# A change to a kernel

A Trainium2 kernel in raw Bass. Each change is traced through the code before it is run; then its result is given, and at the end why.

## The inputs

From the reference program:

~~~python
D_MODEL = 1024
BATCH = 1
SEQ = 512
DEPTH = 1
HEAD_DIM = 64
ROPE_THETA = 10000.0
NORM_EPS = 1e-6
NEG_INF = -1e30
DIFF_HEADS = 4
DIFF_V_DIM = 2 * HEAD_DIM
DIFF_WIDTH = DIFF_HEADS * DIFF_V_DIM
Q_BLOCK = 128
NSA_HEADS = 8
NSA_KV_GROUPS = 2
NSA_HEADS_PER_GROUP = NSA_HEADS // NSA_KV_GROUPS
NSA_WIDTH = NSA_HEADS * HEAD_DIM
KV_COLS = NSA_KV_GROUPS * HEAD_DIM
CMP_BLOCK = 32
CMP_STRIDE = 16
CMP_HIDDEN = 4 * HEAD_DIM
SLC_BLOCK = 64
SLC_TOPK = 16
WINDOW = 512
NSA_Q_BLOCK = 64
N_BRANCHES = 3
MIX_WIDTH = DIFF_WIDTH + NSA_WIDTH
IN_COLS = 2 * DIFF_HEADS * 2 * HEAD_DIM + DIFF_WIDTH + NSA_WIDTH + 6 * KV_COLS + NSA_HEADS * N_BRANCHES
D_FF = ((8 * D_MODEL + 3 * 256 - 1) // (3 * 256)) * 256
DEPTH_2 = 2
N_EVEN = (DEPTH_2 + 1) // 2
N_ODD = DEPTH_2 // 2
D_CONV_A = D_MODEL // 2
N_FOX_HEADS = (D_MODEL // 2) // HEAD_DIM
D_FOX = N_FOX_HEADS * HEAD_DIM
SHORT_CONV_WIDTH = 3
CONFORMER_CONV_WIDTH = 31
BLOCK_Q = 128
_FF_RAW = -(-8 * D_MODEL // 3)
OFF_GB = 0
def setup_inputs(seed=0):
    out = dict(first_inputs(seed))
    for name, value in second_inputs(seed + 1).items():
        if name != "x":
            out[name + "_2"] = value
    return out
def setup_inputs(seed=0):
    import zlib
    import numpy as np
    out = dict(_drawn_inputs(seed))
    spreads = {}
    factors = {'lambda_q2': 8.0,
     'k_cmp_pos': 8.0,
     'b_pw1_2': 5.798,
     'b_dw_2': 3.237,
     'ln_b_2': 6.635,
     'b_pw2_2': 3.814}
    for name, (base, spread) in spreads.items():
        noise = np.random.default_rng([zlib.crc32(name.encode()), seed]).standard_normal(out[name].shape)
        drawn = base * np.exp(spread * noise) if base else spread * noise
        out[name] = jnp.asarray(drawn.astype(out[name].dtype))
    for name, factor in factors.items():
        out[name] = (out[name] * factor).astype(out[name].dtype)
    return out
~~~

## The kernel

This version passes the check below. Parts that the changes do not touch are left out, as marked.

~~~python
import math
from contextlib import ExitStack, contextmanager
import numpy as np
import concourse.bass as bass
from concourse import mybir
P = 128
S = 512
D = 1024
KC = D // P
NB = S // P
HD = 64
F = 2816
FC = F // P
CMP_STRIDE, CMP_LEN = 16, 32
NCMP = (S - CMP_LEN) // CMP_STRIDE + 1
# ... lines 16 to 19 left out
UNIT, DOWN_UNIT = 8, FC // 2
SLOTS, RAW = 4, 4
A_STREAM = ["kc", "vc", "vg0", "vg1", "vg2", "nq0", "nq1", "nq2", "ck0", "cv0", "nq3", "ks", "ck1", "cv1", "kw", "dq0", "ck2", "cv2",
            "dq1", "dq2", "ck3", "cv3", "dq3", "dk0", "w2", "dk1", "dk2", "dk3", "dv0", "dv1", "dv2", "dv3"]
A_CHUNK = {**{f"{w}{c}": 4 * j + c for j, w in enumerate(("dq", "dk", "dv", "nq")) for c in range(4)},
# ... lines 25 to 33 left out
CMP = 32
WOVEN = [f"{w}{c}" for c in range(1, 4) for w in ("gc", "xa", "gb")]
B_ORDER = ["f", "gc0", "xa0", "gb0", "v0", "v1", "v2", "v3"] + [f"{w}{c}" for c in range(4) for w in "qk"] + WOVEN
B_CHUNK = {**{f"{w}{c}": 4 * j + c for j, w in enumerate(("gb", "gc", "xa", "q", "k", "v")) for c in range(4)}, "f": 24}
# ... lines 38 to 47 left out
SEGMENTS = [(UNIT, A_UNITS + KC + 2 * FC), (DOWN_UNIT, 2 * KC),
            (UNIT, len(B_ORDER) + KC + 2 * FC), (DOWN_UNIT, 2 * KC),
            (UNIT, len(CONFORMER) + KC + 2 * FC), (DOWN_UNIT, 2 * KC)]
# ... lines 51 to 74 left out
class Count:
    def __init__(self):
        self.base, self.reg, self.per = {}, None, {}
    def now(self, name, more=0):
        value = self.base.get(name, 0) + more
        return self.reg * self.per[name] + value if self.reg is not None and name in self.per else value
    def take(self, name, n=1):
        self.base[name] = self.base.get(name, 0) + n
        return self.now(name)
# ... lines 84 to 112 left out
FOX_ROUNDS = [r for c in (0, 2) for r in ([(c, 3)], [(c, 0), (c, 2)], [(c + 1, 3)], [(c + 1, 0), (c + 1, 2)], [(c, 1), (c + 1, 1)])]
# ... lines 114 to 126 left out
def of_half(k):
    return slice((k // KC) * H, (k // KC + 1) * H)
def two_blocks(nc, xt, cols_in, tabs_in, angles_in, w8, w11, decay_rows, out):
    ctx = ExitStack()
    with ctx:
        def sb(name, shape, dt=F32, where=None):
            return (where or ctx).enter_context(nc.sbuf_tensor(name, shape, dt))
        def sem(name):
            return ctx.enter_context(nc.semaphore(name))
# ... lines 136 to 139 left out
        raw = sb("raw", [P, RAW, DOWN_UNIT * P])
        w_hi = sb("w_hi", [P, SLOTS, DOWN_UNIT * P], F32R)
        w_lo = sb("w_lo", [P, SLOTS, DOWN_UNIT * P], F32R)
# ... lines 143 to 201 left out
        y_conv = sb("y_conv", [P, 4, S], F32, region)
        padded = sb("padded", [P, S + 2], F32, region)
        read = ExitStack()
        decay = sb("decay", [P, 8, S], F32, read)
        read.close()
        fox_parts = sb("fox_parts", [P, 4, 2, S], F32R, region)
        fox_hi, fox_lo = fox_parts[:, :, 0, :], fox_parts[:, :, 1, :]
        e_fox = sb("e_fox", [P, 2, 4, S], F32, region)
        t_fox = sb("t_fox", [P, 2, 2, S], F32, region)
        neg_max_b = sb("neg_max_b", [P, 32], F32, region)
        row_sum_b = sb("row_sum_b", [P, 32], F32, region)
        inv_sum_b = sb("inv_sum_b", [P, 32], F32, region)
        region.close()
        region = ExitStack()
        forget = sb("forget", [8, 5, S], F32, region)
        region.close()
        region = ExitStack()
        glu = sb("glu", [P, KC, S + TAPS - 1], F32, region)
        y_dw = sb("y_dw", [P, KC, S], F32, region)
        op_hi = sb("op_hi", [P, len(CONV_PE), 2, OP], F32R, region)
        op_lo = sb("op_lo", [P, len(CONV_PE), 2, OP], F32R, region)
        glu_lo = sb("glu_lo", [P, 2, S], F32R, region)
        square_sum = sb("square_sum", [P, S], F32, region)
        ln_mean = sb("ln_mean", [P, NB], F32, region)
        ln_less = sb("ln_less", [P, NB], F32, region)
        region.close()
        psum = ctx.enter_context(nc.psum_tensor("psum", [P, 8, 512], F32))
        STAT_ROW, STAT_COL = 6, 7
        ident = tabs[:, TAB["ident"]:TAB["ident"] + P]
        weights_landed = [sem(f"weights_landed_{j}") for j in range(RAW)]
# ... lines 232 to 239 stand in the diff
        lam_summed, hid_turned, cmp_scored, cmp_transposed = (
            sem(s) for s in ("lam_summed", "hid_turned", "cmp_scored", "cmp_transposed"))
        pair_scored, pair_transposed, pair_mixed = (
            sem(s) for s in ("pair_scored", "pair_transposed", "pair_mixed"))
        pair_maxed, coef_ready, pair_copied_dve, head_done = (
            sem(s) for s in ("pair_maxed", "coef_ready", "pair_copied_dve", "head_done"))
        later_set = sem("later_set")
        pair_exped, pair_copied_act, second_weighed, weighed, combined = (
            sem(s) for s in ("pair_exped", "pair_copied_act", "second_weighed", "weighed", "combined"))
        fox_scored, fox_transposed, fox_mixed, o_turned = (sem(s) for s in ("fox_scored", "fox_transposed", "fox_mixed", "o_turned"))
        fox_maxed, fox_coef, fox_copied_dve = (sem(s) for s in ("fox_maxed", "fox_coef", "fox_copied_dve"))
        fox_exped, fox_copied_act, fox_weighed, fox_values = (
            sem(s) for s in ("fox_exped", "fox_copied_act", "fox_weighed", "fox_values"))
        sum_added, squares_added = sem("sum_added"), sem("squares_added")
        evacuated, summed, col_scaled, col_ready, row_ready = (
            sem(s) for s in ("evacuated", "summed", "col_scaled", "col_ready", "row_ready"))
        post_scaled, h_low = sem("post_scaled"), sem("h_low")
        rope_parted_cos = sem("rope_parted_cos")
        set_up, rope_parted, rope_added, angles_scaled = (sem(s) for s in ("set_up", "rope_parted", "rope_added", "angles_scaled"))
        tok_turned, tok_placed, tok_low, vc_read, w2_read, pads_set = (
            sem(s) for s in ("tok_turned", "tok_placed", "tok_low", "vc_read", "w2_read", "pads_set"))
        conv_chunk, glu_low, chunk_joined = sem("conv_chunk"), sem("glu_low"), sem("chunk_joined")
        mean_ready, ln_step, mean_taken = sem("mean_ready"), sem("ln_step"), sem("mean_taken")
        hid_low, cmp_step, cmp_weighed = (sem(s) for s in ("hid_low", "cmp_step", "cmp_weighed"))
        coef_step, diff_step = sem("coef_step"), sem("diff_step")
        hidden, hidden_low, mix_step, forget_step, glu_ready, tapped, centred, normed = (
            sem(s) for s in ("hidden", "hidden_low", "mix_step", "forget_step", "glu_ready", "tapped", "centred", "normed"))
        glu_high, op_placed, conv_moved, ln_squared = (sem(s) for s in ("glu_high", "op_placed", "conv_moved", "ln_squared"))
        h_high, squared, rooted, lam_exped, gates_ready = (
            sem(s) for s in ("h_high", "squared", "rooted", "lam_exped", "gates_ready"))
        hid_read = sem("hid_read")
        rope_shifted, tok_high, v_out, hid_silu, hid_high, cmp_exped, cmp_turned = (
            sem(s) for s in ("rope_shifted", "tok_high", "v_out", "hid_silu", "hid_high", "cmp_exped", "cmp_turned"))
        diff_squared, diff_rooted = sem("diff_squared"), sem("diff_rooted")
        silu_ready, hidden_high, forget_act, sigmoid_ready, ln_silu = (
            sem(s) for s in ("silu_ready", "hidden_high", "forget_act", "sigmoid_ready", "ln_silu"))
# ... lines 276 to 283 left out
        def block_tokens(kind, j, halves):
            a, first = divmod(j, 8)
            return tok_parts[:, kind, a, 8 * a + first:8 * a + first + 8 * (64 * halves - 1) + 1:8]
        def pair_query(step, m):
            kind, n, b, i = step
            half, t = slice(HD * m, HD * m + HD), slice(i * P, (i + 1) * P)
            return dqk[half, n, t] if kind == "diff" else nqk[half, n, t]
        def pair_keys(step, m):
            kind, n, b, i = step
            half, t = slice(HD * m, HD * m + HD), slice(0, (i + 1) * P)
# ... lines 294 to 296 left out
        def _(sp):
            sp.dma_start(cols[:], cols_in).then_inc(cols_landed, 16)
            n = Count()
            at = {UNIT: 0, DOWN_UNIT: 0}
            def load(tiles, source, i, j):
                slot = j % RAW
                if n.base.get("units_split", 0) + 1 > RAW:
                    sp.wait_ge(units_split, n.now("units_split", 1 - RAW))
                n.take("units_split")
                sp.dma_start(raw[:, slot, 0:tiles * P], source[i]).then_inc(weights_landed[slot], 16)
            for tiles, count in SEGMENTS:
                source = w8 if tiles == UNIT else w11
                peel = SLOTS if n.base.get("units_split", 0) == 0 else 0
# ... lines 310 to 315 left out
                    sp.dma_start(angles, angles_in).then_inc(tabs_landed, 16)
                times, rest = divmod(count - peel, SLOTS)
                phase = n.base.get("units_split", 0)
                first = at[tiles] + peel
                with n.loop(sp, times, units_split=SLOTS) as i:
                    for j in range(SLOTS):
                        load(tiles, source, i * SLOTS + (first + j), phase + j)
                for j in range(rest):
                    load(tiles, source, first + times * SLOTS + j, phase + j)
                at[tiles] += count
            for k in range(2 * KC):
                if k in FINAL_BY_DVE:
                    sp.wait_ge(x_final, FINAL_BY_DVE.index(k) + 1)
                else:
                    sp.wait_ge(x_ready, 5 * 2 * KC + sum(j not in FINAL_BY_DVE for j in range(k + 1)))
                sp.dma_start(out[:, k % KC, of_half(k)], x[:, k % KC, of_half(k)]).then_inc(stored, 16)
            sp.wait_ge(stored, 16 * 2 * KC)
        @block.gpsimd
        def _(pool):
            n = Count()
            def split(tiles, j):
                slot, w = j % SLOTS, tiles * P
                pool.wait_ge(weights_landed[j % RAW], n.take(f"landed_{j % RAW}", 16))
                if n.base.get("units", 0) >= SLOTS:
                    pool.wait_ge(unit_done, n.now("units", 1 - SLOTS))
                pool.sem_inc(unit_taken, 1)
                nc.gpsimd.tensor_scalar(w_hi[:, slot, 0:w], raw[:, j % RAW, 0:w], 1.0, 1.0, ALU.mult, ALU.mult)\
                    .then_inc(high_split, 1)
                pool.wait_ge(high_split, n.take("units"))
                nc.gpsimd.tensor_tensor(w_lo[:, slot, 0:w], raw[:, j % RAW, 0:w], w_hi[:, slot, 0:w].bitcast(F32),
# ... lines 346 to 358 stand in the diff
                    if k in by_dve:
                        continue
                    pool.wait_ge(post_scaled, n.now("post_scaled"))
                    part = x[:, k % KC, of_half(k)]
                    nc.gpsimd.tensor_tensor(part, part, tmp_half(k), ALU.add).then_inc(x_ready, 1)
            def add_chunk(k):
                c = LN_ORDER[k]
                pool.wait_ge(centred, k + 1)
                nc.gpsimd.tensor_tensor(total[:], (y_dw[:, LN_ORDER[0], :] if k == 1 else total[:]), y_dw[:, c, :], ALU.add)\
                    .then_inc(sum_added, 1)
                pool.wait_ge(ln_squared, k + 1)
                nc.gpsimd.tensor_tensor(square_sum[:], square_sum[:], squares[:, k % 2, :], ALU.add).then_inc(squares_added, 1)
            def weigh_pairs():
                for t, (kind, head, b, i) in enumerate(STEPS):
                    c, w = step_col(t), (i + 1) * P
                    if combined_by_dve(t):
                        continue
                    pool.wait_ge(coef_ready, t + 1)
                    if kind == "diff":
                        nc.gpsimd.tensor_scalar(e_ring[:, 1, t % 4, 0:w], e_ring[:, 1, t % 4, 0:w], coef[:, c:c + 1],
                                                None, ALU.mult).then_inc(second_weighed, 1)
                        pool.wait_ge(second_weighed, n.take("second_weighed"))
                        nc.gpsimd.tensor_tensor(e_ring[:, 0, t % 4, 0:w], e_ring[:, 0, t % 4, 0:w], e_ring[:, 1, t % 4, 0:w],
                                                ALU.add).then_inc(weighed, 1)
                    else:
                        nc.gpsimd.tensor_tensor(e_ring[:, :, t % 4, 0:w], e_ring[:, :, t % 4, 0:w],
                                                coef[:, c:c + 2].unsqueeze(2).to_broadcast([P, 2, w]), ALU.mult).then_inc(weighed, 1)
            def weigh_fox(rounds):
                for r in rounds:
                    if r >= len(FOX_ROUNDS):
                        continue
                    steps = FOX_ROUNDS[r]
                    pool.wait_ge(fox_coef, r + 1)
                    for k, (step, off) in enumerate(zip(steps, places(steps))):
                        part, c, w = slice(off, off + (step[1] + 1) * P), 2 * (steps_upto(FOX_ROUNDS, r) + k), (step[1] + 1) * P
                        ins = nc.gpsimd.tensor_tensor(e_fox[:, :, r % 4, part], e_fox[:, :, r % 4, part],
                                                      inv_sum_b[:, c:c + 2].unsqueeze(2).to_broadcast([P, 2, w]), ALU.mult)
                    ins.then_inc(fox_weighed, 1)
            ends, u = [], 0
            for tiles, count in SEGMENTS:
                cuts = [(at + TOGETHER, add_norm) for at in NORMS_AT[:-1] if u < at + TOGETHER <= u + count]
                if u == 0:
                    cuts.insert(0, (A_UNITS + SLOTS, weigh_pairs))
                if u == NORMS_AT[1]:
                    first = u + len(B_ORDER) - len(WOVEN) + SLOTS
                    cuts[1:1] = [(first + j, lambda rounds=rounds: weigh_fox(rounds)) for j, rounds in enumerate(WOVEN_ROUNDS)]
                if u == CONFORMER_AT:
                    at_norm = cuts.pop(0)
                    sums = [(u + at, lambda k=k: add_chunk(k)) for k, at in SUM_AFTER.items()]
                    cuts = [at_norm] + sums + cuts
                for at, action in cuts:
                    ends.append((tiles, at, action))
                if (cuts or [(None, None)])[-1][0] != u + count:
                    ends.append((tiles, u + count, None))
                u += count
            for tiles, end, action in ends:
                count = end - n.base.get("units", 0)
                peel = SLOTS if n.base.get("units", 0) == 0 else 0
# ... lines 417 to 423 stand in the diff
                per = {f"landed_{j}": 16 * SLOTS // RAW for j in range(RAW)}
                if times:
                    with n.loop(pool, times, units=SLOTS, **per):
                        for j in range(SLOTS):
                            split(tiles, phase + j)
                for j in range(rest):
                    split(tiles, phase + j)
                if action:
                    action()
            add_norm(FINAL_BY_DVE)
        @block.tensor
        def _(pe):
            n = Count()
            def three(out_ap, lhs, rhs, first, last):
                pe.matmul(out_ap, lhs[0], rhs[0], start=first, stop=False)
                pe.matmul(out_ap, lhs[0], rhs[1], start=False, stop=False)
                return pe.matmul(out_ap, lhs[1], rhs[0], start=False, stop=last)
            def next_unit():
                slot = n.base.get("units_split", 0) % SLOTS
                pe.wait_ge(units_split, n.take("units_split"))
                return [lambda t, w=w: w[:, slot, t * P:(t + 1) * P] for w in (w_hi, w_lo)]
            def next_bank():
                g = n.base.get("group", 0)
                if g >= 4:
                    pe.wait_ge(evacuated, n.now("group", -3))
                n.take("group")
                return g % 4
            def feature_unit(h, tiles=UNIT, first=True, last=True, bank=None, width=S, k_wait=None):
                w = next_unit()
                for t in range(tiles):
                    if k_wait is not None:
# ... lines 455 to 484 left out
            def last_unit(h, tiles, banks, first):
                w = next_unit()
                for t in range(tiles):
                    mm = three(psum[:, banks[0], 0:H], [w[0](t), w[1](t)], [part[:, 0:H] for part in h(t)], first and t == 0, t == tiles - 1)
# ... lines 489 to 493 left out
                for t in range(tiles):
                    mm = three(psum[:, banks[1], H:S], [w[0](t), w[1](t)], [part[:, H:S] for part in h(t)], first and t == 0, t == tiles - 1)
# ... lines 496 to 498 left out
            def opening(order, h):
                banks, units = [], []
                for u in range(OPEN):
                    banks.append(next_bank())
                    if u < OPEN - 1:
                        units.append(next_unit())
                start = n.base.get("h_low", 0)
                n.take("h_low", KC)
                def part(u, t):
                    c = order[t]
                    return three(psum[:, banks[u], :], [units[u][0](c), units[u][1](c)], h(c), t == 0, t == KC - 1)
                for t in range(KC - 2):
                    pe.wait_ge(h_low, start + t + 1)
                    for u in range(OPEN - 1):
                        part(u, t)
                    if t == OPENED_LATE:
                        units.append(next_unit())
                    for k in range(t + 1 if t == OPENED_LATE else 0):
                        part(OPEN - 1, k)
                    if t > OPENED_LATE:
                        part(OPEN - 1, t)
                pe.wait_ge(h_low, start + KC)
                for u in range(OPEN):
                    part(u, KC - 2)
                    part(u, KC - 1).then_inc(unit_done, 1)
            def opening_by_halves():
                banks, units = [], []
                for u in range(TOGETHER):
                    banks.append(next_bank())
                    units.append(next_unit())
                start = n.base["h_low"]
                n.take("h_low", 2 * KC)
                for k in range(2 * KC):
                    t = k % KC
                    pe.wait_ge(h_low, start + k + 1)
                    for u in range(TOGETHER):
                        mm = three(psum[:, banks[u], of_half(k)], [units[u][0](t), units[u][1](t)], [h_hi[:, t, of_half(k)], h_lo[:, t, of_half(k)]],
# ... lines 536 to 550 left out
            def w_out(order=tuple(range(KC)), h=h_of):
# ... lines 552 to 555 left out
                last_unit(h, UNIT, banks, True)
            def swiglu():
                opening_by_halves()
                times = (2 * FC - OPEN) // 4
                with n.loop(pe, times, units_split=4, group=4):
# ... lines 561 to 564 left out
                def hidden_of(part):
                    return lambda t: [g_hi[:, part * DOWN_UNIT + t, :], g_lo[:, part * DOWN_UNIT + t, :]]
                for c in range(KC - 1):
                    bank = next_bank()
                    for part in range(2):
                        if c == 0:
                            pe.wait_ge(hidden_low, start + (part + 1) * DOWN_UNIT)
                        feature_unit(hidden_of(part), DOWN_UNIT, part == 0, part == 1, bank)
                banks = [next_bank(), next_bank()]
                w = next_unit()
                for t in range(DOWN_UNIT):
                    for j in range(2):
                        mm = three(psum[:, banks[j], j * H:(j + 1) * H], [w[0](t), w[1](t)], [part[:, j * H:(j + 1) * H] for part in hidden_of(0)(t)],
# ... lines 578 to 583 left out
            def pair_attention(warm, extra):
                pe.wait_ge(rope_added, len(ROPES))
                for t in range(len(STEPS) + PAIR_MIX):
                    if t < len(STEPS):
# ... lines 588 to 590 left out
                        elif t == 1:
# ... lines 592 to 660 left out
            def fox_scores(r, first):
# ... lines 662 to 667 left out
                for k, (step, off) in enumerate(zip(steps, places(steps))):
                    diagonal = slice(off + step[1] * P, off + (step[1] + 1) * P)
                    for m in range(2):
                        pe.matmul(psum[:, fox_bank(first, m), diagonal], ident16[:], causal16[:], start=k == 0, stop=False, skip_group_check=True)
                for step, off in zip(steps, places(steps)):
                    c, i = step
                    for m in range(2):
                        rows = slice(HD * m, HD * m + HD)
# ... lines 676 to 678 left out
            def fox_mix(r):
# ... lines 680 to 683 left out
                for step, off in zip(steps, places(steps)):
# ... lines 685 to 715 left out
            def free_bank(name):
# ... lines 717 to 720 left out
                elif earlier and earlier[-1] in TOKEN_MAJOR:
                    pe.wait_ge(v_out, TOKEN_MAJOR.index(earlier[-1]) + 1)
                elif earlier:
                    pe.wait_ge({"vc": vc_read, "hidden": hid_read, "turned": hid_silu, "w2": w2_read}[earlier[-1]], 1)
                return A_BANK[name]
            def token_tiles(name, tiles_of_unit, width, first_bank=None):
                k = 0
                for u, tiles in enumerate(tiles_of_unit):
                    slot = n.base.get("units_split", 0) % SLOTS
                    pe.wait_ge(units_split, n.take("units_split"))
                    for t in range(tiles):
                        part = slice(t * width, (t + 1) * width)
                        for b in range(NB):
                            if first_bank is not None:
# ... lines 735 to 737 left out
                            block = slice(b * P, (b + 1) * P)
                            mm = three(psum[:, bank, 0:width], [h_hi[:, k, block], h_lo[:, k, block]],
                                       [w_hi[:, slot, part], w_lo[:, slot, part]], k == 0, k == KC - 1)
# ... lines 741 to 744 left out
            def compress(q):
# ... lines 746 to 748 left out
                for kind in range(2):
                    slot = n.base.get("units_split", 0) % SLOTS
                    pe.wait_ge(units_split, n.take("units_split"))
                    for t in range(4):
                        j, part = 4 * q + t, slice(t * 2 * P, (t + 1) * 2 * P)
                        place = slice(kind * 2 * P, (kind + 1) * 2 * P)
                        pe.matmul(psum[:, A_BANK["hidden"], place], block_tokens(kind, j, 2), w_hi[:, slot, part],
                                  start=j == 0 and kind == 0, stop=False, skip_group_check=True)
                        mm = pe.matmul(psum[0:HD, A_BANK["hidden"], place], block_tokens(kind, j, 1), w_lo[:, slot, part],
                                       start=False, stop=j == 15, skip_group_check=True)
                    mm.then_inc(unit_done, 1)
            def turn_hidden():
                pe.wait_ge(hid_read, 1)
                bank = free_bank("turned")
                for m in range(2):
                    for kind in range(2):
                        place = slice(m * P + kind * HD, m * P + (kind + 1) * HD)
                        mm = pe.matmul(psum[:, bank, place], hid_rows[:, kind, m * P:(m + 1) * P], both_halves[:], start=True, stop=True)
                mm.then_inc(hid_turned, 1)
            def second_layer():
# ... lines 769 to 773 left out
                for g in range(2):
                    part = slice((2 + g) * CMP, (2 + g) * CMP + NCMP)
                    for m in range(2):
                        mm = three(psum[0:NCMP, bank, HD + g * HD:2 * HD + g * HD], [hid_hi[:, m, part], hid_lo[:, m, part]],
                                   [w[0](2 + m)[:, 0:HD], w[1](2 + m)[:, 0:HD]], m == 0, m == 1)
                mm.then_inc(unit_done, 1)
            def cmp_scores(i):
                if i == 0:
                    pe.wait_ge(w2_read, 1)
                    pe.wait_ge(rope_added, ROPES.index("nq3") + 1)
                for head in range(8):
                    g = head // 4
                    mm = pe.matmul(psum[:, 6 + g, CMP * (head % 4):CMP * (head % 4) + NCMP],
                                   nqk[HD * g:HD * g + HD, head % 4, i * P:(i + 1) * P],
                                   k_cmp[HD * g:HD * g + HD, g * CMP:g * CMP + NCMP], start=True, stop=True)
                mm.then_inc(cmp_scored, 1)
            def cmp_turn(i):
                pe.wait_ge(cmp_weighed, i + 1)
                if i:
                    pe.wait_ge(cmp_turned, i)
                for g in range(2):
                    mm = pe.transpose(psum[:, 6 if i == NB - 1 else 0, g * P:(g + 1) * P], e_ring[:, 0, i, g * P:(g + 1) * P], ident)
                mm.then_inc(cmp_transposed, 1)
            def feature(name, k_wait=None):
                feature_unit(h_of, bank=free_bank(name), k_wait=k_wait)
            pe.wait_ge(set_up, 1)
            stay_warm(7, 3)
            pe.wait_ge(set_up, 2)
            pe.matmul(psum[:, 4, 0:2], ones[0:HD, :], lam[0:HD, 0:2], start=True, stop=True).then_inc(lam_summed, 1)
            n.take("h_low", KC)
            n.take("units_split", 2)
            for t in range(KC + 3):
                for u, c in ((0, t), (1, t - 3)):
                    if not 0 <= c < KC:
                        continue
# ... lines 809 to 815 stand in the diff
            pe.wait_ge(lam_exped, 1)
            col_stat()
            for k in token_tiles("vg", (3, 3, 2), VG):
                if k == 1:
                    row_stat()
            feature("nq0")
            feature("nq1")
            feature("nq2")
            compress(0)
            feature("nq3")
            feature("ks")
            compress(1)
            feature("kw")
            feature("dq0")
            compress(2)
            feature("dq1")
            feature("dq2")
            compress(3)
            feature("dq3")
            turn_hidden()
            feature("dk0")
            second_layer()
            feature("dk1")
            cmp_scores(0)
            feature("dk2")
            feature("dk3")
            cmp_turn(0)
            cmp_scores(1)
            for k in token_tiles("dv", (2, 2, 2, 2), 4 * P):
                if k in (3, 5):
# ... lines 846 to 903 left out
        def _(act):
            n = Count()
            def copy(out_ap, in_ap, **kw):
                return nc.scalar.activation(out_ap, in_ap, ACT.Copy, **kw)
# ... lines 908 to 914 left out
            def roots(place=slice(0, NB)):
                act.wait_ge(col_scaled, n.take("col_scaled"))
                nc.scalar.activation(root[:, place], variance[:, place], ACT.Sqrt).then_inc(rooted, 1)
            def last_square(k, j, bias):
                kw = dict(bias=col(bias, KC - 1)) if bias else {}
                act.wait_ge(unit_done if j else half_done, NORMS_AT[k] if j else k + 1)
                place, bank = slice(j * H, (j + 1) * H), n.base["evacuated"] % 4
                nc.scalar.activation(squares[:, 1, place], psum[:, bank, place], ACT.Square, **kw).then_inc(squared, 1)
                n.take("evacuated")
            def outputs(m, k, bias=None):
# ... lines 925 to 931 left out
                roots(slice(0, 2))
            def norm(pre, k, bias=None):
                def high(j):
                    act.wait_ge(x_ready, n.take("x_ready"))
                    copy(h_hi[:, j % KC, of_half(j)], x[:, j % KC, of_half(j)], scale=col(pre, j % KC)).then_inc(h_high, 1)
# ... lines 937 to 940 left out
                roots(slice(2, NB))
# ... lines 942 to 950 left out
            def swiglu(m, k):
                def chunk(f):
# ... lines 953 to 956 left out
                    copy(g_hi[:, f, :], squares[:, 1, :]).then_inc(hidden_high, 1)
# ... lines 958 to 963 left out
            def pair_attention(extra):
                for t in range(len(STEPS) + PAIR_MIX + 2):
                    r = t - PAIR_TURN
                    if 0 <= r < len(STEPS):
# ... lines 968 to 971 left out
                        if STEPS[r][0] == "nsa" and STEPS[r][3] in COPIED_BY_ACT:
                            copy(t_ring[:, r % 2, :, 0:w], psum[:, 4:6, 0:w]).then_inc(pair_copied_act, 1)
                        else:
                            copy(t_ring[:, r % 2, 0, 0:w], psum[:, 4 + (r % 2 if STEPS[r][0] == "diff" else 0), 0:w]).then_inc(pair_copied_act, 1)
# ... lines 976 to 983 left out
                    if NSA_FROM <= r < len(STEPS) and STEPS[r][2:] == (2, 0):
                        head = STEPS[r][1]
                        act.wait_ge(pair_mixed, r + 1)
                        copy(h_hi[:, 4 + head, :], psum[:, 6 + head % 2, :]).then_inc(h_high, 1)
                    extra(t)
            def fox_round(t):
                r = t - FOX_TURN
                if 0 <= r < len(FOX_ROUNDS):
                    w = width(FOX_ROUNDS[r])
                    act.wait_ge(fox_transposed, r + 1)
                    if r >= 2:
                        act.wait_ge(fox_mixed, r - 1)
                    copy(t_fox[:, r % 2, 0, 0:w], psum[:, 4, 0:w]).then_inc(fox_copied_act, 1)
                if t < len(FOX_ROUNDS):
                    steps = FOX_ROUNDS[t]
                    for k, (step, off) in enumerate(zip(steps, places(steps))):
                        done, part = steps_upto(FOX_ROUNDS, t) + k, slice(off, off + (step[1] + 1) * P)
                        for m in range(2):
                            act.wait_ge(fox_maxed, 2 * done + m + 1)
                            nc.scalar.activation(e_fox[:, m, t % 4, part], e_fox[:, m, t % 4, part], ACT.Exp, scale=-1.0,
                                                 bias=neg_max_b[:, 2 * done + m:2 * done + m + 1], accum_out=row_sum_b[:, 2 * done + m:2 * done + m + 1])\
                                .then_inc(fox_exped, 1)
                r = t - FOX_MIX
                if r in FOX_ENDS:
                    act.wait_ge(fox_mixed, r + 1)
                    for c in (FOX_ROUNDS[r][0][0], FOX_ROUNDS[r][1][0]):
                        copy(fox_hi[:, c, :], psum[:, 6 + c % 2, :]).then_inc(h_high, 1)
            def turn_outputs(first, banks, **kw):
                for c in range(4):
                    act.wait_ge(o_turned, n.take("o_turned"))
                    copy(h_hi[:, first + c, :], psum[:, 4 + c % banks, :], **kw).then_inc(h_high, 1)
            act.dma_start(x[:, 0:2, :], xt[:, 0:2, :]).then_inc(x_landed[0], 16)
# ... lines 1016 to 1024 stand in the diff
                if c >= 3:
                    act.wait_ge(summed, c - 2)
                nc.scalar.activation(psum[:, 6 + c % 2, :] if c else total[:], x[:, c, :], ACT.Square).then_inc(squared, 1)
            load_sqrt()
            n.take("summed", KC - 1)
            roots()
            def shift(name):
                r = ROPES.index(name)
                act.wait_ge(rope_parted, r + 1)
                for p in range(0, P, 32):
                    ins = copy(psum[p:p + 32, A_BANK[name], :], tmp[p ^ 32:(p ^ 32) + 32, r % 2, :])
                ins.then_inc(rope_shifted, 1)
            def cmp_exp(i):
                act.wait_ge(cmp_step, 7 * i + (i > 0) + 5)
                nc.scalar.activation(e_ring[:, 0, i, 0:256], e_ring[:, 0, i, 0:256], ACT.Exp).then_inc(cmp_exped, 1)
            def cmp_copy(i):
                act.wait_ge(cmp_transposed, i + 1)
                copy(t_cmp[:, :, i * P:(i + 1) * P], psum[:, 6 if i == NB - 1 else 0, 0:256].rearrange("p (g q) -> p g q", g=2))\
                    .then_inc(cmp_turned, 1)
            shift("kc")
            act.wait_ge(col_ready, 1)
            act.wait_ge(unit_done, a_done("vg2"))
            for b in range(NB):
                bank, scale = A_BANK[f"vg_{b}"], scale_col[:, b:b + 1]
                copy(v_nsa[:, :, b, :], psum[:, bank, 0:2 * P].rearrange("p (w f) -> p w f", w=2), scale=scale)
                copy(gates[:, b, :], psum[:, bank, 2 * P:VG], scale=scale).then_inc(v_out, 1)
            for kind in range(2):
                act.wait_ge(tok_placed, 2 * (kind + 1))
                copy(tok_parts[:, kind, :, 0:S], tok[:, kind, :, :]).then_inc(tok_high, 1)
            shift("nq0")
# ... lines 1055 to 1059 left out
            copy(hid_rows[:].rearrange("p k m -> p (k m)"), psum[:, A_BANK["hidden"], :]).then_inc(hid_read, 1)
# ... lines 1061 to 1064 left out
            copy(hid_hi[:], hid[:]).then_inc(hid_high, 1)
# ... lines 1066 to 1077 left out
            for b in range(NB):
                copy(v_diff[:, b, :], psum[:, A_BANK[f"dv_{b}"], :], scale=scale_col[:, b:b + 1]).then_inc(v_out, 1)
# ... lines 1080 to 1104 left out
            for b in range(NB):
                copy(v_fox[:, b, :], psum[:, 4 + b, :], scale=scale_col[:, b:b + 1]).then_inc(fox_values, 1)
# ... lines 1107 to 1109 left out
            for c in range(4):
# ... lines 1111 to 1113 left out
                copy(h_hi[:, c, :], y_conv[:, c, :]).then_inc(h_high, 1)
# ... lines 1115 to 1124 left out
            def place(c):
# ... lines 1126 to 1129 left out
                copy(psum[:, HIGH_BANK, :].bitcast(F32R), glu[:, c, TAPS - 1:]).then_inc(glu_high, 1)
                for g in range(2):
                    rows, others = slice(g * HD, (g + 1) * HD), slice((1 - g) * HD, (2 - g) * HD)
                    high = glu[rows, c, TAPS - 1:]
                    copy(op_hi[rows, j, g, TAPS - 1:OP], high[:, 0:OP - TAPS + 1]).then_inc(op_placed, 1)
                    copy(op_hi[others, j, g, TAPS - 1 - SHIFT:OP], high).then_inc(op_placed, 1)
# ... lines 1136 to 1138 left out
                    copy(op_lo[rows, j, g, TAPS - 1:OP], low[:, 0:OP - TAPS + 1]).then_inc(op_placed, 1)
                    copy(op_lo[others, j, g, TAPS - 1 - SHIFT:OP], low).then_inc(op_placed, 1)
            def move(c):
                for g in range(2):
                    rows, others = slice(g * HD, (g + 1) * HD), slice((1 - g) * HD, (2 - g) * HD)
                    act.wait_ge(unit_done, CONFORMER_AT + CONFORMER.index(f"c{c}{'ab'[g]}") + 1)
                    copy(y_dw[rows, c, REACH:S], psum[others, n.base["evacuated"] % 4, 0:S - REACH]).then_inc(conv_moved, 1)
# ... lines 1146 to 1178 left out
            for c in range(KC):
# ... lines 1180 to 1185 left out
                copy(h_hi[:, c, :], squares[:, c % 2, :]).then_inc(h_high, 1)
# ... lines 1187 to 1191 left out
            roots(slice(2, NB))
            act.wait_ge(x_ready, 1)
        @block.vector
        def _(dve):
# ... lines 1196 to 1216 left out
            def low_part(c, pre, place=slice(0, S)):
                dve.wait_ge(h_high, n.take("h_high"))
                v.scalar_tensor_tensor(h_lo[:, c, place], x[:, c, place], col(pre, c), h_hi[:, c, place].bitcast(F32),
                                       ALU.mult, ALU.subtract).then_inc(h_low, 1)
# ... lines 1221 to 1227 left out
            def last_out(m, j, bias):
                dve.wait_ge(squared, n.take("squared"))
                place = slice(j * H, (j + 1) * H)
# ... lines 1231 to 1236 left out
            def norm(m, post, pre, units, bias=None):
# ... lines 1238 to 1250 left out
                def add(k):
                    dve.wait_ge(post_scaled, scaled_base + k + 1)
                    part = x[:, k % KC, of_half(k)]
                    v.tensor_tensor(part, part, tmp_half(k), ALU.add).then_inc(x_ready if pre else x_final, 1)
# ... lines 1255 to 1257 left out
                half_variance(2, slice(0, 2))
                last_out(m, 0, bias)
                half_inverse(slice(0, 2))
# ... lines 1261 to 1266 left out
                n.take("unit_done", units)
                last_out(m, 1, bias)
                if pre:
                    scale(3)
                    low(1)
                    half_variance(1, slice(2, NB))
                    low(2)
                    scale(4)
                    half_inverse(slice(2, NB))
# ... lines 1276 to 1289 left out
                else:
                    half_variance(1, slice(2, NB))
                    scale(3)
                    half_inverse(slice(2, NB))
# ... lines 1294 to 1310 left out
            def outputs(m, units, bias=None):
                for c in range(KC - 1):
                    source = group(units)
# ... lines 1314 to 1318 left out
            def swiglu(m):
                def chunk(f):
# ... lines 1321 to 1326 left out
                    v.tensor_tensor(g_lo[:, f, :], squares[:, 1, :], g_hi[:, f, :].bitcast(F32), ALU.subtract)\
# ... lines 1328 to 1334 left out
            def low_of_bank(c, bank, scale=None):
                dve.wait_ge(h_high, n.take("h_high"))
                hi = h_hi[:, c, :].bitcast(F32)
                if scale is not None:
                    ins = v.scalar_tensor_tensor(h_lo[:, c, :], psum[:, bank, :], scale, hi, ALU.mult, ALU.subtract)
                else:
                    ins = v.tensor_tensor(h_lo[:, c, :], psum[:, bank, :], hi, ALU.subtract)
# ... lines 1342 to 1388 left out
            def fox_round(t, first):
# ... lines 1390 to 1396 left out
                if t < len(FOX_ROUNDS):
# ... lines 1398 to 1403 left out
                    for k, (step, off) in enumerate(zip(steps, places(steps))):
# ... lines 1405 to 1408 left out
            def fox_ends(t):
                if t < len(FOX_ROUNDS):
                    part = slice(2 * steps_upto(FOX_ROUNDS, t), 2 * steps_upto(FOX_ROUNDS, t + 1))
                    dve.wait_ge(fox_exped, part.stop)
                    v.reciprocal(inv_sum_b[:, part], row_sum_b[:, part]).then_inc(fox_coef, 1)
                r = t - FOX_MIX
                if r in FOX_ENDS:
                    for c in (FOX_ROUNDS[r][0][0], FOX_ROUNDS[r][1][0]):
                        dve.wait_ge(h_high, n.take("h_high"))
                        v.tensor_tensor(fox_lo[:, c, :], psum[:, 6 + c % 2, :], fox_hi[:, c, :].bitcast(F32), ALU.subtract).then_inc(h_low, 1)
# ... lines 1419 to 1443 left out
            v.tensor_tensor(lam[:, 4:5], lam[:, 3:4], lam[:, 2:3], ALU.subtract).then_inc(set_up, 1)
# ... lines 1445 to 1459 left out
            def rope_sum(name):
# ... lines 1461 to 1464 left out
                if name == "kc":
                    for g in range(2):
                        half = slice(g * HD, (g + 1) * HD)
# ... lines 1468 to 1477 left out
            def place_vc():
                dve.wait_ge(unit_done, a_done("vc"))
                bank = psum[:, A_BANK["vc"], :]
                for g in range(2):
                    half = slice(g * HD, (g + 1) * HD)
# ... lines 1483 to 1496 left out
            def low_tokens(kind):
                dve.wait_ge(tok_high, kind + 1)
                dve.wait_ge(pads_set, 1)
                v.tensor_tensor(tok_parts[:, kind, :, S:2 * S], tok[:, kind, :, :], tok_parts[:, kind, :, 0:S].bitcast(F32), ALU.subtract)\
                    .then_inc(tok_low, 1)
            def cmp_softmax(i):
# ... lines 1503 to 1518 left out
                v.tensor_tensor(e, e, cmp_small[:, 0, i, :].unsqueeze(2).to_broadcast([P, 8, 32]), ALU.subtract).then_inc(cmp_step, 1)
# ... lines 1520 to 1540 left out
            v.tensor_tensor(hid_lo[:], hid[:], hid_hi[:].bitcast(F32), ALU.subtract).then_inc(hid_low, 1)
# ... lines 1542 to 1560 left out
            def diff_norm(t):
# ... lines 1562 to 1572 left out
                if 33 <= t < 33 + 2 * NB and t % 2 == 1:
                    b = (t - 33) // 2
                    dve.wait_ge(diff_step, NB + 2)
                    part = o_diff[:, b, :].rearrange("p (h e) -> p h e", h=4)
                    v.tensor_tensor(part, part, diff_ms[:, 1, 4 * b:4 * b + 4].unsqueeze(2).to_broadcast([P, 4, P]), ALU.mult)\
# ... lines 1578 to 1584 left out
            def forget_gates(bank):
# ... lines 1586 to 1595 left out
                v.tensor_tensor(forget[:, 1, :], forget[:, 0, :], forget[:, 4, :], ALU.subtract).then_inc(forget_step, 1)
# ... lines 1597 to 1642 left out
            for j, name in enumerate(WOVEN):
# ... lines 1644 to 1659 left out
                elif name[:2] == "gb":
                    conv_first(c)
            conv_rest(3)
            for c in range(4):
                dve.wait_ge(h_high, n.take("h_high"))
                v.tensor_tensor(h_lo[:, c, :], y_conv[:, c, :], h_hi[:, c, :].bitcast(F32), ALU.subtract).then_inc(h_low, 1)
# ... lines 1666 to 1674 left out
            def conv_taps(count):
                acc = psum[:, TAP_BANK, :]
                for t in range(n.base.get("taps", 0), n.take("taps", count)):
                    c, k = divmod(t, TAPS)
                    if k == 0:
# ... lines 1680 to 1682 left out
                        elif c:
# ... lines 1684 to 1698 left out
            def glu_chunk(c, taps=0):
# ... lines 1700 to 1708 left out
                if c in CONV_PE:
# ... lines 1710 to 1714 left out
                    v.tensor_tensor(glu_lo[:, j % 2, :], glu[:, c, TAPS - 1:], psum[:, HIGH_BANK, :], ALU.subtract).then_inc(glu_low, 1)
            def conv_out(c):
                j = c - CONV_PE[0]
                for g in range(2):
                    rows = slice(g * HD, (g + 1) * HD)
# ... lines 1720 to 1760 left out
            def less_mean(c):
                v.tensor_tensor(y_dw[:, c, :], y_dw[:, c, :], psum[:, HIGH_BANK, :], ALU.subtract).then_inc(mean_taken, 1)
# ... lines 1763 to 1766 left out
            for c in range(KC + 1):
# ... lines 1768 to 1774 left out
                if c:
                    dve.wait_ge(h_high, n.take("h_high"))
                    v.tensor_tensor(h_lo[:, c - 1, :], squares[:, (c - 1) % 2, :], h_hi[:, c - 1, :].bitcast(F32), ALU.subtract)\
# ... lines 1778 to 1786 left out
    which, sign = np.arange(P) % 32, np.where(np.arange(P) % HD < 32, 1.0, -1.0)[:, None]
# ... lines 1788 to 1814 left out
def lay_out(a):
# ... lines 1816 to 1821 left out
    all8 = slice(0, 8)
# ... lines 1823 to 1835 left out
    chunk = {name: slice(A_CHUNK[name] * P, (A_CHUNK[name] + 1) * P) for name in ("vs", "vw")}
    vg = np.concatenate([of_rows[:, :, chunk["vs"]], of_rows[:, :, chunk["vw"]], of_rows[:, :, 22 * P:22 * P + 24]], axis=2)
    for name in A_STREAM:
# ... lines 1839 to 1841 left out
        elif name[:2] == "vg":
            wide.append(stack_rows(list(vg[3 * j:min(3 * j + 3, KC)])))
        elif name[:2] == "dv":
# ... lines 1845 to 1848 left out
    def swiglu(gate, up, w_down):
        for f in range(FC):
            wide.extend([tiles_of(gate, all8, f), tiles_of(up, all8, f)])
        for c in range(KC):
            down.extend([tiles_of(w_down, slice(DOWN_UNIT * h, DOWN_UNIT * (h + 1)), c) for h in range(2)])
# ... lines 1854 to 1858 left out
    for name in B_ORDER:
        if name[0] == "v":
            j, columns = int(name[1]), slice(B_CHUNK["v0"] * P, (B_CHUNK["v3"] + 1) * P)
# ... lines 1862 to 1893 left out
    for j, name in enumerate(("lambda_q1", "lambda_k1", "lambda_q2", "lambda_k2")):
        cols[0:HD, COL["lam"] + j] = a[name][0]
    angles, tables = shape_tables()
    return {
        "in_xt": np.ascontiguousarray(a["x"][0].reshape(S, KC, P).transpose(2, 1, 0)),
        "in_cols": cols, "in_tables": tables, "in_angles": angles,
        "in_wide": np.ascontiguousarray(np.stack(wide)).reshape(len(wide), P, UNIT * P),
# ... lines 1901 to 1915 left out
~~~

## The check

Each version is built for the chip and then run in the instruction-level simulator with its race detector on. The run must end, and the outputs must be finite and agree with the reference within bounds. A version can fail by a data race, a semaphore race, a deadlock, NaN or inf, wrong values, a read of memory that it has not written, or a refusal by the build. The simulator fills memory that was never written with NaN and refuses most reads of bytes that still belong to an earlier tile.

## Change 1, to the kernel above

~~~diff
--- before.py
+++ after.py
@@ -232,8 +232,8 @@
         x_landed = [sem(f"x_landed_{j}") for j in range(4)]
         cols_landed, tabs_landed, decay_stored, decay_landed, stored = (
             sem(s) for s in ("cols_landed", "tabs_landed", "decay_stored", "decay_landed", "stored"))
-        unit_taken, high_split, units_split, first_high, first_half = (
-            sem(s) for s in ("unit_taken", "high_split", "units_split", "first_high", "first_half"))
+        unit_taken, high_split, units_split, first_high, early_high, first_half = (
+            sem(s) for s in ("unit_taken", "high_split", "units_split", "first_high", "early_high", "first_half"))
         x_ready, x_final, half_done = sem("x_ready"), sem("x_final"), sem("half_done")
         unit_done, column_added, row_spread, pivot_added, ln_columns, mean_spread = (
             sem(s) for s in ("unit_done", "column_added", "row_spread", "pivot_added", "ln_columns", "mean_spread"))
@@ -346,13 +346,19 @@
                                         ALU.subtract).then_inc(units_split, 1)
             def split_first(tiles):
                 w = tiles * P
-                pool.wait_ge(weights_landed[0], n.take("landed_0", 16))
-                pool.sem_inc(unit_taken, 1)
-                for part, high_done, low_done in ((slice(0, w // 2), first_high, first_half), (slice(w // 2, w), high_split, units_split)):
-                    nc.gpsimd.tensor_scalar(w_hi[:, 0, part], raw[:, 0, part], 1.0, 1.0, ALU.mult, ALU.mult).then_inc(high_done, 1)
-                    pool.wait_ge(high_done, 1)
-                    nc.gpsimd.tensor_tensor(w_lo[:, 0, part], raw[:, 0, part], w_hi[:, 0, part].bitcast(F32), ALU.subtract).then_inc(low_done, 1)
-                n.take("units")
+                halves = slice(0, w // 2), slice(w // 2, w)
+                for j in range(2):
+                    pool.wait_ge(weights_landed[j], n.take(f"landed_{j}", 16))
+                    pool.sem_inc(unit_taken, 1)
+                    for k, (part, low_done) in enumerate(zip(halves, (first_half, units_split))):
+                        if j == 0 and k == 0:
+                            nc.gpsimd.tensor_scalar(w_hi[:, j, part], raw[:, j, part], 1.0, 1.0, ALU.mult, ALU.mult).then_inc(first_high, 1)
+                            pool.wait_ge(first_high, 1)
+                        else:
+                            pool.wait_ge(early_high, 2 * j + k)
+                        nc.gpsimd.tensor_tensor(w_lo[:, j, part], raw[:, j, part], w_hi[:, j, part].bitcast(F32), ALU.subtract).then_inc(low_done, 1)
+                    pool.sem_inc(high_split, 1)
+                    n.take("units")
             def add_norm(by_dve=(0,)):
                 for k in range(2 * KC):
                     n.take("post_scaled")
@@ -417,7 +423,7 @@
                 for j in range(peel):
                     if j == 0:
                         split_first(tiles)
-                    else:
+                    elif j > 1:
                         split(tiles, j)
                 times, rest = divmod(count - peel, SLOTS)
                 phase = n.base.get("units", 0)
@@ -809,7 +815,7 @@
                     if u == 0:
                         pe.wait_ge(h_low, c + 1)
                     if c in (0, KC // 2):
-                        pe.wait_ge(units_split if u or c else first_half, u + 1)
+                        pe.wait_ge(units_split if c else first_half, u + 1)
                     mm = three(psum[:, u, :], [w_hi[:, u, c * P:(c + 1) * P], w_lo[:, u, c * P:(c + 1) * P]], h_of(c), c == 0, c == KC - 1)
                     if c == KC - 1:
                         mm.then_inc(unit_done, 1)
@@ -1016,9 +1022,18 @@
             act.wait_ge(set_up, 1)
             copy(spare[:], ones[:, 0:1])
             act.wait_ge(cols_landed, 16)
+            early = slice(0, UNIT * HD), slice(UNIT * HD, UNIT * P)
             for c in range(KC):
                 act.wait_ge(x_landed[c // 2], 16)
                 copy(h_hi[:, c, :], x[:, c, :], scale=col("attn_pre", c)).then_inc(h_high, 1)
+                if c == 1:
+                    act.wait_ge(weights_landed[0], 16)
+                    copy(w_hi[:, 0, early[1]], raw[:, 0, early[1]]).then_inc(early_high, 1)
+                if c == 5:
+                    act.wait_ge(weights_landed[1], 16)
+                    copy(w_hi[:, 1, early[0]], raw[:, 1, early[0]]).then_inc(early_high, 1)
+                if c == 7:
+                    copy(w_hi[:, 1, early[1]], raw[:, 1, early[1]]).then_inc(early_high, 1)
             act.wait_ge(lam_summed, 1)
             nc.scalar.activation(lam[:, 2:4], psum[:, 4, 0:2], ACT.Exp).then_inc(lam_exped, 1)
             for c in range(KC):
~~~

### Trace

1. The hunks, in order.
 - Semaphores: `early_high` is a new name beside `first_high`.
 - `split_first`: now covers units 0 and 1 (raw slots 0 and 1, w slots 0 and 1). Pool rounds only the first half of unit 0. The other three halves wait on `early_high`. `first_half` and `units_split` each get one increment per unit, and `high_split` gets a `sem_inc` per unit.
 - Peel loop: `j == 1` is skipped.
 - Tensor engine: at c = 0 both u values now wait on `first_half`; at c = 4 both wait on `units_split`.
 - Scalar engine: three copies of raw halves into `w_hi`, after c = 1, 5 and 7, with waits on `weights_landed[0]` and `weights_landed[1]`.

2. Slices. With `tiles = UNIT = 8`, w = 1024, so `halves` is 0:512 and 512:1024. `early` is `slice(0, UNIT * HD)` = 0:512 and `slice(UNIT * HD, UNIT * P)` = 512:1024. Pool writes `w_hi[:, 0, 0:512]`. ScalarE writes `w_hi[:, 0, 512:1024]`, then `w_hi[:, 1, 0:512]`, then `w_hi[:, 1, 512:1024]`. All four halves are written, each once.

3. `early_high` values. Pool waits on `2 * j + k`: (j=0,k=1) gives 1, (1,0) gives 2, (1,1) gives 3. ScalarE increments after c=1 (slot 0 second half), c=5 (slot 1 first half) and c=7 (slot 1 second half), so value 1, 2 or 3 means exactly the half that Pool then reads. ScalarE is a strict FIFO and each increment is attached to its copy, so each value names finished data.

4. Can Pool read `w_hi[:, 0, 0:512]` early? The write increments `first_high`, and `pool.wait_ge(first_high, 1)` stands before the subtraction. The wait is explicit, which also covers the case of Q7 cores that are not ordered among themselves.

5. Pool's counters. Unit 0 takes `landed_0` = 16 and unit 1 takes `landed_1` = 16. After `split_first`, units = 2. The peel loop does nothing at j = 1. At j = 2, `split` waits for `landed_2` = 16, skips the `unit_done` wait (2 < 4), and its rounding increments `high_split`. `n.take("units")` gives 3. The two `sem_inc` make 2, and the rounding makes 3. At j = 3 the wait is 4 and the value 4. The loop starts with units = 4, so `high_split` and `units` remain equal, and a later split of slot 1 expects `landed_1` = 32, which is the second load there.

6. Could the `sem_inc(high_split, 1)` mislead, since a sequencer increment does not signal that earlier engine work is complete? It follows waits for `early_high` (and `first_high` for unit 0), so both `w_hi` halves of that unit are complete when it fires; only the `w_lo` subtraction may be in flight, and `high_split` does not speak for that. Could split(2)'s wait for 3 be met without its own rounding? Only two increments precede that rounding, so value 3 needs it. No printed waiter on another engine exists for `high_split`.

7. `units_split` and `first_half`. Unit 0 raises `first_half` to 1, then `units_split` to 1; unit 1 raises them to 2 and 2. Unit 2 gives `units_split` = 3. The totals per unit match the old ones, so `n.take("units_split", 2)` on the tensor engine still fits.

8. The tensor engine's first trips. t = 0: u = 0, c = 0 waits `h_low` 1 and `first_half` 1, then reads `w_hi`/`w_lo` slot 0, columns 0:128. t = 3: u = 1, c = 0 waits `first_half` 2, which follows the unit 1 first-half subtraction, itself behind `early_high` 2. t = 4: u = 0, c = 4 waits `units_split` 1, which covers 512:1024 of slot 0. t = 7: u = 1, c = 4 waits `units_split` 2, which covers the second half of slot 1. t = 10: u = 1, c = 7 is the last. Every read of ScalarE's bytes is ordered ScalarE → `early_high` → Pool → tensor engine.

9. Is there a cycle? The tensor engine at t = 3 needs ScalarE to pass c = 5. ScalarE's loop waits only on `x_landed[0..3]` and `weights_landed[0]`, `[1]`; its wait on `lam_summed` is after the loop, and the tensor engine raises that before its own loop. Pool's unit 1 needs ScalarE past c = 7, likewise fed by DMAs. The first four loads wait for no `units_split`, as `n.base + 1 > RAW` is false for them. Lines 310 to 315, which issue the rest of x and might use `unit_taken`, are left out. The second `unit_taken` now follows only `early_high` 1, and the third follows `early_high` 3; no printed line waits on `unit_taken`.

10. Does a raw buffer get reloaded under ScalarE's copy? Load 4 (slot 0) waits `units_split` 1, and that subtraction waited for `early_high` 1. Load 5 (slot 1) waits `units_split` 2, which stands behind `early_high` 3, after both slot 1 copies. The same chain keeps `weights_landed[0]` and `[1]` at 16 until ScalarE has passed its waits, so one DMA alone can meet each of them. The Trainium skill's page on DMA warns of two DMAs in flight sharing a semaphore; here there is one in flight per slot.

11. Overwrite of `w_hi`: split of unit 4 writes slot 0 after `unit_done` 1, and unit 5 writes slot 1 after `unit_done` 2. Pool has already waited on `early_high` 3, so write-after-write against ScalarE is ordered too.

12. Operands and values. The copies read fp32 SBUF and write F32R SBUF, the kind of output the `h_hi` copy just above uses from fp32 x. `w_lo` is `raw` minus the actual `w_hi`, so a rounding unlike Pool's would be taken up by the low part. ScalarE is documented as reading and writing SBUF on its own ports. `h_high` gets no added increment, so the low parts on VectorE keep their counts. The printed semaphore list has about 120 names against the 256 on the core, of which some are reserved.

13. Weighing. The riskiest new access is ScalarE's read of `raw[:, 1, ...]` after c = 7 against load 5, closed by `pool.wait_ge(early_high, 2 * j + k)` before the subtraction that raises `units_split` to 2. Counts, halves and ordering agree in every traced trip. The residual risk is an unseen waiter on `unit_taken` or `high_split`. The forecast is a pass.

Verdict before the run: it passes the check (chance of passing: 88 in 100).

### Result

The version passed the check. It also gave the right result on a Trainium2 chip.

## Why change 1 passed

A near version failed with a semaphore race:

~~~text
SemaphoreRace: Activation (I-8729) increments semaphore 116:first_high from 1 to 2 and is not ordered after Pool (I-397)'s wait for it >= 1, which can be met by Pool (I-395) (incremented it to 1) and also by this update: on hardware the wait may pass after either.
~~~

From that version to this one:

~~~diff
--- before.py
+++ after.py
@@ -233,6 +233,6 @@
         cols_landed, tabs_landed, decay_stored, decay_landed, stored = (
             sem(s) for s in ("cols_landed", "tabs_landed", "decay_stored", "decay_landed", "stored"))
-        unit_taken, high_split, units_split, first_high, first_half = (
-            sem(s) for s in ("unit_taken", "high_split", "units_split", "first_high", "first_half"))
+        unit_taken, high_split, units_split, first_high, early_high, first_half = (
+            sem(s) for s in ("unit_taken", "high_split", "units_split", "first_high", "early_high", "first_half"))
         x_ready, x_final, half_done = sem("x_ready"), sem("x_final"), sem("half_done")
         unit_done, column_added, row_spread, pivot_added, ln_columns, mean_spread = (
@@ -347,13 +347,16 @@
             def split_first(tiles):
                 w = tiles * P
-                halves = (slice(0, w // 2), first_high, first_half), (slice(w // 2, w), high_split, units_split)
+                halves = slice(0, w // 2), slice(w // 2, w)
                 for j in range(2):
                     pool.wait_ge(weights_landed[j], n.take(f"landed_{j}", 16))
                     pool.sem_inc(unit_taken, 1)
-                    for part, high_done, low_done in halves:
-                        if j == 0 and high_done is first_high:
-                            nc.gpsimd.tensor_scalar(w_hi[:, j, part], raw[:, j, part], 1.0, 1.0, ALU.mult, ALU.mult).then_inc(high_done, 1)
-                        pool.wait_ge(high_done, j + 1)
+                    for k, (part, low_done) in enumerate(zip(halves, (first_half, units_split))):
+                        if j == 0 and k == 0:
+                            nc.gpsimd.tensor_scalar(w_hi[:, j, part], raw[:, j, part], 1.0, 1.0, ALU.mult, ALU.mult).then_inc(first_high, 1)
+                            pool.wait_ge(first_high, 1)
+                        else:
+                            pool.wait_ge(early_high, 2 * j + k)
                         nc.gpsimd.tensor_tensor(w_lo[:, j, part], raw[:, j, part], w_hi[:, j, part].bitcast(F32), ALU.subtract).then_inc(low_done, 1)
+                    pool.sem_inc(high_split, 1)
                     n.take("units")
             def add_norm(by_dve=(0,)):
@@ -1026,10 +1029,10 @@
                 if c == 1:
                     act.wait_ge(weights_landed[0], 16)
-                    copy(w_hi[:, 0, early[1]], raw[:, 0, early[1]]).then_inc(high_split, 1)
+                    copy(w_hi[:, 0, early[1]], raw[:, 0, early[1]]).then_inc(early_high, 1)
                 if c == 5:
                     act.wait_ge(weights_landed[1], 16)
-                    copy(w_hi[:, 1, early[0]], raw[:, 1, early[0]]).then_inc(first_high, 1)
+                    copy(w_hi[:, 1, early[0]], raw[:, 1, early[0]]).then_inc(early_high, 1)
                 if c == 7:
-                    copy(w_hi[:, 1, early[1]], raw[:, 1, early[1]]).then_inc(high_split, 1)
+                    copy(w_hi[:, 1, early[1]], raw[:, 1, early[1]]).then_inc(early_high, 1)
             act.wait_ge(lam_summed, 1)
             nc.scalar.activation(lam[:, 2:4], psum[:, 4, 0:2], ACT.Exp).then_inc(lam_exped, 1)
~~~

The change is easiest to break in how Pool learns that a half of `w_hi` is rounded, because two engines now round halves and Pool subtracts all four from `raw`.

Here each semaphore has one incrementing engine at a time. `first_high` is raised once, by Pool's own rounding, before `pool.wait_ge(first_high, 1)`. `early_high` is raised only by ScalarE, in the order 1, 2, 3 that `pool.wait_ge(early_high, 2 * j + k)` expects, and the increments are attached to copies on a strict FIFO queue.

In the near version ScalarE's copy of `w_hi[:, 1, early[0]]` also raised `first_high`. Pool's wait for `j + 1` = 1 could then be met by I-395 or by the Activation update I-8729, which nothing orders after wait I-397 or after I-395. The count would not show that `w_hi[:, 0, 0:512]` was rounded, so `w_lo` could be formed from stale bytes.

The near version also put ScalarE's second-half increments on `high_split`. Now Pool alone raises it, for units 0 and 1 by `pool.sem_inc(high_split, 1)` after both halves' waits, so `split` still meets 3 and 4. The deciding rule, that no unordered increment may also meet a wait, comes from the message.

The trace in hindsight. The forecast was right. Step 3 decided it, with steps 4 to 6: separate counters, each with ordered increments.

Step 7 is false: "The totals per unit match the old ones". `units_split` matches, but `first_half` was raised once, for unit 0, and now reaches 2.

Step 9 is false: "The second `unit_taken` now follows only `early_high` 1". It also follows `first_high` 1 and `weights_landed[1]` 16. Neither slip changes the conclusion.

Step 9 rested on left-out lines for x's remaining loads and for `unit_taken` waiters. The pass settles both doubts for the simulated program, and the chip gave the right result in its run.

To carry over. When part of one engine's work moves to another, check each wait on a shared semaphore for an unordered increment from the new engine that could also meet it; give that engine its own semaphore where one could.
